# A change to a kernel

A Trainium2 kernel in raw Bass. Each change is traced through the code before it is run; then its result is given, and at the end why.

## The inputs

From the reference program:

~~~python
D_MODEL = 1024
BATCH = 1
SEQ = 2048
DEPTH = 1
DEC_BATCH = 8
DEC_SEQ = 8
PAST_LEN = 16384
PAGE_SIZE = 128
N_MEM = 256
MIX_WIDTH = 2 * D_MODEL
ML_WIDTH = D_MODEL
ML_HEADS = 4
ML_HEAD_DIM = ML_WIDTH // ML_HEADS
CONV_CH = D_MODEL // 2
CONV_K = 3
XA_WIDTH = D_MODEL // 2
XA_HEADS = 4
XA_HEAD_DIM = XA_WIDTH // XA_HEADS
CHUNK = 64
EPS = 1e-6
IN_SIZES = [ML_WIDTH] * 5 + [ML_HEADS, ML_HEADS] + [CONV_CH] * 4 + [XA_WIDTH] * 2
IN_COLS = sum(IN_SIZES)
kernel_name = "hybrid_mlstm_shortconv_memxattn_step"
_drawn_inputs = setup_inputs
def setup_inputs(seed: int = 0) -> dict:
    key = jax.random.key(seed)
    ks = jax.random.split(key, 20)
    nrm = jax.random.normal
    f32 = jnp.float32
    x_prompt = nrm(ks[0], (BATCH, SEQ, D_MODEL), f32)
    x_sample = nrm(ks[1], (DEC_BATCH, DEC_SEQ, D_MODEL), f32)
    state_mlstm_C = 0.05 * nrm(ks[2], (DEPTH, DEC_BATCH, ML_HEADS, ML_HEAD_DIM, ML_HEAD_DIM), f32)
    state_mlstm_n = 0.5 * nrm(ks[3], (DEPTH, DEC_BATCH, ML_HEADS, ML_HEAD_DIM), f32)
    state_mlstm_m = jax.random.uniform(ks[4], (DEPTH, DEC_BATCH, ML_HEADS), f32, 0.0, 4.0)
    state_conv = 0.5 * nrm(ks[5], (DEPTH, DEC_BATCH, CONV_K - 1, CONV_CH), f32)
    cache_mem_k = nrm(ks[6], (DEPTH, DEC_BATCH, N_MEM, XA_HEADS, XA_HEAD_DIM), f32)
    cache_mem_v = nrm(ks[7], (DEPTH, DEC_BATCH, N_MEM, XA_HEADS, XA_HEAD_DIM), f32)
    mem_prompt = nrm(ks[8], (BATCH, N_MEM, D_MODEL), f32)
    g_norm = 1.0 + 0.05 * nrm(ks[9], (DEPTH, D_MODEL), f32)
    w_in = nrm(ks[10], (DEPTH, D_MODEL, IN_COLS), f32) * D_MODEL ** -0.5
    forget_bias = jnp.tile(jnp.linspace(3.0, 6.0, ML_HEADS, dtype=f32), (DEPTH, 1))
    b_if = jnp.concatenate([0.1 * nrm(ks[11], (DEPTH, ML_HEADS), f32),
                            forget_bias + 0.1 * nrm(ks[12], (DEPTH, ML_HEADS), f32)], axis=-1)
    g_head = 1.0 + 0.05 * nrm(ks[13], (DEPTH, ML_WIDTH), f32)
    conv_w = nrm(ks[14], (DEPTH, CONV_K, CONV_CH), f32) * CONV_K ** -0.5
    conv_b = 0.02 * nrm(ks[15], (DEPTH, CONV_CH), f32)
    g_mem = 1.0 + 0.05 * nrm(ks[16], (DEPTH, D_MODEL), f32)
    w_mem_kv = nrm(ks[17], (DEPTH, D_MODEL, 2 * XA_WIDTH), f32) * D_MODEL ** -0.5
    w_out = nrm(ks[18], (DEPTH, MIX_WIDTH, D_MODEL), f32) * MIX_WIDTH ** -0.5
    g_final = 1.0 + 0.05 * nrm(ks[19], (D_MODEL,), f32)
    return {"x_prompt": x_prompt, "x_sample": x_sample,
            "state_mlstm_C": state_mlstm_C, "state_mlstm_n": state_mlstm_n,
            "state_mlstm_m": state_mlstm_m, "state_conv": state_conv,
            "cache_mem_k": cache_mem_k, "cache_mem_v": cache_mem_v,
            "mem_prompt": mem_prompt,
            "g_norm": g_norm, "w_in": w_in, "b_if": b_if, "g_head": g_head,
            "conv_w": conv_w, "conv_b": conv_b, "g_mem": g_mem, "w_mem_kv": w_mem_kv,
            "w_out": w_out, "g_final": g_final}
def setup_inputs(seed=0):
    import zlib
    import numpy as np
    out = dict(_drawn_inputs(seed))
    spreads = {}
    factors = {'g_head': 2.912, 'conv_b': 8.0, 'cache_mem_k': 3.737, 'cache_mem_v': 2.917}
    for name, (base, spread) in spreads.items():
        noise = np.random.default_rng([zlib.crc32(name.encode()), seed]).standard_normal(out[name].shape)
        drawn = base * np.exp(spread * noise) if base else spread * noise
        out[name] = __import__('jax').numpy.asarray(drawn.astype(out[name].dtype))
    for name, factor in factors.items():
        out[name] = (out[name] * factor).astype(out[name].dtype)
    return out
~~~

## The kernel

This version passes the check below. Parts that the changes do not touch are left out, as marked.

~~~python
from contextlib import ExitStack
import concourse.bass as bass
from concourse import mybir
F32 = mybir.dt.float32
F32R = mybir.dt.float32r
ALU = mybir.AluOpType
ACT = mybir.ActivationFunctionType
AX = mybir.AxisListType
P = 128
D = 1024
KD = D // P
T = 2048
# ... lines 13 to 15 left out
NT = T // P
# ... lines 17 to 27 left out
KM = 8
SQ = 32
# ... lines 30 to 37 left out
def wait(eng, sem, value):
    if isinstance(value, int) and value <= 0:
        return
    eng.wait_ge(sem, value)
def layer(nc, x_prompt, x_sample, st_C, st_n, st_m, st_conv, mem_k, mem_v, mem_prompt,
# ... lines 43 to 46 left out
    with ctx:
        S, X, M = (Semaphores(nc, stage) for stage in ("proj", "attend", "recur"))
# ... lines 49 to 53 left out
        w = dict(
            qk=dram("scr_qk", (16, P, TT)), xa=dram("scr_xa", (8, P, TT)), vo=dram("scr_vo", (16, P, TS)), vob=dram("scr_vob", (3, T // SQ, SQ, SQ, SQ)), z=dram("scr_z", (8, P, TT)),
# ... lines 56 to 64 left out
        def overlay(at, name, shape, dt=F32):
# ... lines 66 to 69 left out
        last_y = overlay(0, "last_y", [P, 2, KM, P], F32R)
# ... lines 71 to 76 left out
        yh, yl = (overlay(137216 + 4 * D * i, name, [P, KM, P], F32R) for i, name in enumerate(("out_yh", "out_yl")))
# ... lines 78 to 97 left out
        wmh, wml = sb(ctx, "wm_h", [P, KM, D], F32R), sb(ctx, "wm_l", [P, KM, D], F32R)
# ... lines 99 to 116 left out
PASS = 2 * HALF
# ... lines 118 to 125 left out
    at = a - PASS * s
# ... lines 127 to 150 left out
def pair_weights(w_in, kind, i):
    rows = w_in[0].rearrange("(k p) n -> p k n", p=P)
    if kind in ("u", "cv"):
        first, second = {"u": (1, 2), "cv": (0, 3)}[kind]
        return [(slice(P * j, P * (j + 1)), rows[:, :, COL_CV + a * CC + P * i:COL_CV + a * CC + P * (i + 1)])
                for j, a in enumerate((first, second))]
    at = FIRST_COLUMN[kind] + 2 * P * i
    return [(slice(0, 2 * P), rows[:, :, at:at + 2 * P])]
# ... lines 159 to 166 left out
class Counts:
    def __init__(self):
# ... lines 169 to 173 left out
        for s, kind, i in JOBS:
# ... lines 175 to 184 left out
            if kind == "gate":
# ... lines 186 to 188 left out
                continue
# ... lines 190 to 197 left out
            elif kind in ("u", "cv"):
# ... lines 199 to 211 left out
def project(nc, block, S, X, sb, bank, ident, w, xf, convw, wstage, xh, xl, rows, junk, raw, work, yh, yl, columns, x_prompt, x_sample,
# ... lines 213 to 254 left out
    th = (work[:, 0:PASS], work[:, PASS + 2:2 * PASS + 2])
# ... lines 256 to 270 left out
    def moved(u):
        return sum(1 if x < 2 else len(pieces(0, x - 2)) for x in range(u + 1))
# ... lines 273 to 293 left out
        s, at = q // UNITS_A_PASS, place(q) - after
        return at // EVERY if s < PASSES - 1 and at >= 0 and at % EVERY == 0 and at // EVERY < 6 else None
    def dest(q, n):
        s, kind, i = JOBS[q]
        c = slice(PASS * s, PASS * (s + 1))
        to, at = {"qk": (w["qk"], 2 * i), "z": (w["z"], 2 * i),
                  "qx": (w["xa"], 2 * i), "zx": (w["xa"], 4 + 2 * i), "cv": (w["yc"], i)}[kind]
        return to[at + n, :, c]
    def store_squares(sp, q, n, sem):
        s, kind, i = JOBS[q]
        f, made = 2 * (i % 4) + n, stage[:, CN.pair[q] % 2, n, :]
        groups = (min(T, PASS * (s + 1)) - PASS * s) // SQ
        to = w["vob"][("v", "o", "qk").index(kind), PASS // SQ * s:PASS // SQ * s + groups]
        for b in range(4):
            sp.dma_start(to[:, :, 4 * f + b, :].rearrange("g i j -> i g j"),
                         made[SQ * b:SQ * (b + 1), 0:SQ * groups].rearrange("p (g j) -> p g j", j=SQ)).then_inc(sem, 16)
        if s == PASSES - 1 and kind != "qk":
            sp.dma_start(w["vo"][8 * (kind == "o") + f], made[:, SQ * groups:PASS]).then_inc(sem, 16)
# ... lines 312 to 321 left out
    def tile_pieces(s, i):
        return sum(len(pieces(x + 1, j)) for x in range(s + 1) for j in range(6) if (x, j) <= (s, i))
    @block.sync
    def _(sp):
# ... lines 326 to 358 left out
        def store(q):
# ... lines 360 to 370 left out
            for n in stored_rows(kind)[::-1]:
                if kind in ("z", "zx"):
                    sp.wait_ge(S["post"], CN.posted[q][0] + 2 - n)
                elif kind == "cv":
# ... lines 375 to 385 left out
        def load_x(q):
            i = turned_tile(q, LOADS)
            if i is not None:
# ... lines 389 to 397 left out
                for f in range(4):
                    sp.dma_start(x_squares(n)[SQ * f:SQ * (f + 1)].rearrange("p k (g c) -> p k g c", c=SQ),
                                 rows.rearrange("(g r) (k f c) -> f r k g c", r=SQ, f=4, c=SQ)[f]).then_inc(S["x_squares_loaded"], 16)
        def spread_rate(q):
            i = turned_tile(q, RATES)
            if i is not None:
# ... lines 404 to 408 left out
            if i is not None:
# ... lines 410 to 472 left out
        def conv_weight(q):
            k = (q - G - 1) // 6
            if q > G and (q - G) % 6 == 1 and k < 4:
                wait(sp, S["wc_low"], k)
                sp.dma_start(wstage[:, :], w_out[0, (KM + k) * P:(KM + k + 1) * P, :]).then_inc(S["wstage_loaded"], 16)
# ... lines 478 to 513 left out
    def _(pool):
# ... lines 515 to 546 left out
        def rstd(q):
            i = turned_tile(q, SQUARES)
            if i is None:
# ... lines 550 to 558 left out
            c = slice(i, i + 1)
# ... lines 560 to 582 left out
    def _(pe):
# ... lines 584 to 677 left out
        for q in range(N):
            if JOBS[q][1] == "gate":
# ... lines 680 to 682 left out
                continue
# ... lines 684 to 706 left out
    def _(act):
        def w_high(q, b):
# ... lines 709 to 715 left out
            act.activation(halves(q, b)[0], source(q, b), ACT.Copy).then_inc(S["w_high"], 1)
        def x_high(q, b):
            if first_of_pass(q):
# ... lines 719 to 722 left out
                act.activation(xh[:, b], xf[:, b], ACT.Copy).then_inc(S["x_high"], 1)
        def evacuate(q, i):
# ... lines 725 to 728 left out
            if i in (0, 1, 2, 4):
# ... lines 730 to 735 left out
                act.activation(snap[:, n, :], g if n == 1 else b, ACT.Copy).then_inc(S["snap"], 1)
# ... lines 737 to 745 left out
        def tanh(q, n):
# ... lines 747 to 751 left out
            dst = thc[:, :] if kind == "cv" else th[n]
# ... lines 753 to 770 left out
        def gate_chain(q):
# ... lines 772 to 782 left out
            if at == 24:
                act.wait_ge(S["columns_turned"], 1)
                for n, name in enumerate(("gc", "wsc", "emc")):
                    act.activation(columns[name][:, :, :], bank[6][:, n * R96:n * R96 + H * NT].rearrange("p (h c) -> p h c", h=H),
                                   ACT.Copy).then_inc(S["columns_made"], 1)
                act.wait_ge(S["gate_set"], 7)
                for j in range(4):
                    rows = slice(32 * j, 32 * j + DT)
                    act.activation(columns["sg"][rows], bank[7][rows, 0:24].rearrange("p (n i h) -> p n i h", n=3, i=2),
                                   ACT.Copy).then_inc(S["columns_made"], 1)
        def small_back(q):
            if q == 3:
                act.wait_ge(S["small_turned"], 1)
                act.activation(small[:, :], bank[7][:, 0:88], ACT.Copy).then_inc(S["small_ready"], 1)
                act.activation(work[:, 2104:2112], bank[7][:, 0:8], ACT.Copy).then_inc(S["small_ready"], 1)
            if q == G + 19:
                act.wait_ge(S["states_turned"], 1)
                act.activation(crow, bank[7][0:72, 0:P], ACT.Copy).then_inc(S["crow_ready"], 1)
        def conv_weight(q):
            at = q - G - 4
            if at >= 0 and at % 6 == 0 and at // 6 < 4:
                k = at // 6
                act.wait_ge(S["wstage_loaded"], 16 * (k + 1))
                act.activation(wch[:, k, :], wstage[:, :], ACT.Copy).then_inc(S["wc_high"], 1)
        def square_tile(q):
            i = turned_tile(q, SQUARES)
            if i is None:
# ... lines 810 to 822 left out
        def square_rows(u):
            n, c = row_count(u), slice(u, u + 1)
# ... lines 825 to 829 left out
        def first_high(b):
# ... lines 831 to 835 left out
            act.activation(xh[:, b], xf[:, b], ACT.Copy).then_inc(S["x_high"], 1)
# ... lines 837 to 846 left out
        def memory_out(q, i):
            if q == 0 and i == 3:
                act.wait_ge(S["wkv_used"], KD)
                act.wait_ge(S["rstd_ready"], 2)
                for n in range(4):
                    act.activation(kvs[:, n, :], bank[4 + n][:, :], ACT.Copy, scale=rs1[:, n // 2:n // 2 + 1]).then_inc(S["kv_copied"], 1)
# ... lines 853 to 858 left out
            if q == 1 and i == 0:
                for st in range(2):
                    act.wait_ge(S["key_turned"], st + 1)
                    act.activation(mkT[:, :, st * P:(st + 1) * P], bank[4 + st].ap().rearrange("p (h s) -> p h s", h=H),
                                   ACT.Copy).then_inc(S["mkT_ready"], 1)
                act.wait_ge(S["mkT_ready"], 2)
                act.dma_start(w["mkT"], mkT).then_inc(S["mkT_stored"], 16)
        def next_stage(q, i):
            if q != N - 1:
                return
            if i == 1:
                act.wait_ge(X["first_inputs"], 48)
                act.activation(yh[:, 0:4, :], yc0, ACT.Copy).then_inc(X["cv_high"], 1)
# ... lines 872 to 896 left out
    def _(dve):
# ... lines 898 to 923 left out
        def gated(q, n):
# ... lines 925 to 927 left out
            dve.scalar_tensor_tensor(c, th[n], 1.0, c, ALU.add, ALU.mult).then_inc(S["post"], 1)
# ... lines 929 to 1053 left out
        def turn_squares(q):
            i = turned_tile(q, TURNS)
            if i is None:
# ... lines 1057 to 1065 left out
        def scale_rows(q, kh):
            i = turned_tile(q, SCALES)
            if i is None:
# ... lines 1069 to 1081 left out
        def norm_rows(u):
            n, c = row_count(u), slice(u, u + 1)
# ... lines 1084 to 1175 left out
def load_gates(sp, w, br, t, sem):
    c = slice(t * P, (t + 1) * P)
    sp.dma_start(br[t % 2][:, 0, :, :], w["negr"][:, c].partition_broadcast(P)).then_inc(sem, 16)
    sp.dma_start(br[t % 2][:, 1, :, :], w["a"][:, c].partition_broadcast(P)).then_inc(sem, 16)
def load_squares(sp, w, n, tile, t, sem):
    g = P // SQ
# ... lines 1182 to 1184 left out
def attend(nc, block, before, S, overlay, bank, w, ident, raw, work, convw, area, nT, mask, smask, kv, late_w, res, yh, yl, wmh, wml, gh,
# ... lines 1186 to 1216 left out
    at = {job: n for n, job in enumerate(jobs)}
# ... lines 1218 to 1228 left out
    def cols(t):
        return slice(t * P, t * P + width(t))
# ... lines 1231 to 1233 left out
    def _(sp):
# ... lines 1235 to 1264 left out
        for t in range(NT):
# ... lines 1266 to 1268 left out
            for n in range(2):
                k = 2 * (t - WM_FIRST) + n
                if 0 <= k < KM:
# ... lines 1272 to 1278 left out
            if t == WM_FIRST + KM // 2:
# ... lines 1280 to 1304 left out
    def _(pe):
# ... lines 1306 to 1337 left out
        def weigh_values(n):
            kind, t = jobs[n]
            pe.wait_ge(S["pT_ready"], 2 * n + 2)
            wait(pe, S["xa_gated"], sum(k == "t" for k, _ in jobs[:n]))
            wait(pe, S["s_pv_copied"], sum(k == "s" for k, _ in jobs[:n]))
# ... lines 1343 to 1370 left out
        def out_conv(t, halves=(0, 1)):
            pe.wait_ge(S["cv_split"], t + 1)
            for k in range(4):
                for n in halves:
                    if k == 0:
                        wait(pe, S["res_added"], 2 * (t - 1) + n + 1)
                    out, c = bank[OUT[n]][:, :], slice(512 * n, 512 * (n + 1))
# ... lines 1378 to 1383 left out
        def out_xa(t):
            pe.wait_ge(S["xa_split"], t + 1)
            for n in range(2):
                for k in range(4, KM):
                    if t == 0 and n == 0:
                        pe.wait_ge(S["wx_low"], k - 3)
                    out, c = bank[OUT[n]][:, :], slice(512 * n, 512 * (n + 1))
                    pe.matmul(out, yh[:, k, :], wxh[k][:, c], start=False, stop=False)
                    pe.matmul(out, yh[:, k, :], wxl[k][:, c], start=False, stop=False)
                    m = pe.matmul(out, yl[:, k, :], wxh[k][:, c], start=False, stop=(k == KM - 1))
# ... lines 1394 to 1427 left out
    def _(act):
        def wx_high(k):
            act.wait_ge(S[f"wx_loaded{(k - 4) // 2}"], 32)
            act.activation(wxh[k], late_weights(raw)[:, k - 4, :], ACT.Copy).then_inc(S["wx_high"], 1)
        def conv_high(t):
            if t < TILES:
                wait(act, S[f"yc_loaded{t % 2}"], 16 * ((t + 1) // 2))
                wait(act, S["cv_used"], t)
                act.activation(yh[:, 0:4, 0:width(t)], yc[t % 2][:, :, 0:width(t)], ACT.Copy).then_inc(S["cv_high"], 1)
        def xa_high(t):
# ... lines 1438 to 1442 left out
            act.activation(yh[:, 4:8, 0:width(t)], xst[:, :, :] if t < NT else sy[:, :, :], ACT.Copy).then_inc(S["xa_high"], 1)
# ... lines 1444 to 1451 left out
        def p_back(n):
            wait(act, S["pv_summed"], sum(k == "t" for k, _ in jobs[:n]))
            wait(act, S["s_pv_summed"], sum(k == "s" for k, _ in jobs[:n]))
            for i in range(2):
                act.wait_ge(S["p_turned"], 2 * n + i + 1)
                act.activation(pT[:, 2 * i:2 * i + 2, :, :],
                               bank[TURN[i]].ap().rearrange("p (h s t) -> p h s t", h=2, s=2), ACT.Copy).then_inc(S["pT_ready"], 1)
        def load_keys(b):
# ... lines 1460 to 1463 left out
            for j in range(4):
                act.dma_start(ksq[SQ * j:SQ * (j + 1), b % 4, :].rearrange("p (h i c) -> p h i c", h=H, c=SQ),
                              mem_k[0, b, :, :, SQ * j:SQ * (j + 1)].rearrange("(i r) h c -> r h i c", r=SQ)
                              ).then_inc(S[f"s_K_loaded{b % 4}"], 16)
        def wm_high(k):
            if 0 <= k < KM:
# ... lines 1470 to 1472 left out
                act.activation(wmh[:, k, :], wst[k % 2], ACT.Copy, scale=gh[:, k:k + 1]).then_inc(S["wm_high"], 1)
# ... lines 1474 to 1484 left out
        for t in range(TILES):
# ... lines 1486 to 1494 left out
            for n in todo:
# ... lines 1496 to 1498 left out
                else:
# ... lines 1500 to 1502 left out
                    act.activation(pvs.rearrange("p j e -> p (j e)"), bank[PV][:, :], ACT.Copy).then_inc(S["s_pv_copied"], 1)
            if t == 0:
                load_keys(0)
                act.wait_ge(S["s_n_turned"], 1)
                act.activation(nT[:, :, :], bank[SPARE][:, 0:2 * DB * H].rearrange("p (d r) -> p d r", d=2),
                               ACT.Copy).then_inc(S["s_n_copied"], 1)
    @block.vector
    def _(dve):
# ... lines 1511 to 1516 left out
        def wm_low(k):
            if 0 <= k < KM:
# ... lines 1519 to 1526 left out
        def turn_keys(b):
            if not 0 <= b < DB:
                return
            dve.wait_ge(S[f"s_K_loaded{b % 4}"], 64 * (b // 4 + 1))
            dve.transpose(KT[:, b, :, :].rearrange("p h s -> p (h s)"), ksq[:, b % 4, :]).then_inc(S["s_KT_ready"], 1)
# ... lines 1532 to 1559 left out
        def gate_samples(i):
            dve.wait_ge(S["s_pv_turned"], i + 1)
            for j in range(4):
                c = slice((4 * i + j) * DT, (4 * i + j + 1) * DT)
                dve.scalar_tensor_tensor(sy[:, :, c], bank[SPARE].ap().rearrange("p (j h x) -> p j h x", j=4, h=H)[:, j, :, 0:DT],
                                         0.5, sxa[:, 4:8, c], ALU.mult, ALU.mult).then_inc(S["s_gated"], 1)
        def add(t):
            r = slice(0, width(t))
            dve.wait_ge(S[f"x_loaded{t % 2}"], 16 * (t // 2 + 1))
            for n in range(2):
                c = slice(512 * n, 512 * (n + 1))
# ... lines 1571 to 1583 left out
        for t in range(TILES):
# ... lines 1585 to 1593 left out
            turn_keys(t - 2)
# ... lines 1595 to 1616 left out
def front_of(t):
    return t // 2 if t % 2 == 0 and t // 2 < UNITS else None
def back_of(t):
    return t // 2 if t > 0 and t % 2 == 1 and t // 2 < UNITS else None
def recur(nc, block, before, S, overlay, bank, w, ident, raw, last_y, work, wide, syhl, area, nT, mask, smask, columns, late_w, res, yh, yl,
# ... lines 1622 to 1626 left out
    SQUARES_FROM = 2
# ... lines 1628 to 1630 left out
    th = [th0, wide[:, 0:1024]]
    qs = wide[:, 1024:2048].rearrange("p (f t) -> p f t", f=8)
    kw = [a.rearrange("p (h d) -> p h d", h=H) for a in (wide[:, 2048:3072], overlay(22560, "m_kw1", [P, D])[:, :])]
    kb = overlay(18464, "m_kb", [P, D])
# ... lines 1635 to 1643 left out
    sy = work[:, 1024:1536].rearrange("p (f t) -> p f t", f=8)
    nrow = work[0:DB * H, 1536:1792]
    skw = work[:, 1792:2048].rearrange("p (d x) -> p d x", d=2)
    oss, oms, osl = work[:, 2064:2081], work[:, 2081:2098], work[:, 2098:2102]
    so, gf = overlay(8224, "m_s_o", [P, 2, HD]), overlay(10272, "m_gf", [P, D])
    acc = (overlay(46080, "m_acc0", [P, D]), overlay(50176, "m_acc1", [P, D]), overlay(14368, "m_acc2", [P, D]))
    few = overlay(32768, "m_few", [P, 64])
    half, den, rden, ssq, msq, rinv, coef = (few[:, H * i:H * (i + 1)] for i in range(7))
    sden, srden, sssq, smsq, srinv, scoef = (few[:, 28 + i:29 + i] for i in range(6))
    ones_of, ors = few[:, 34:38], few[:, 38:38 + TILES]
    skp = overlay(33024, "m_s_kp", [P, 2, 2, P])
    sv = overlay(35584, "m_s_v", [P, 2, HE])
    sgc, swsc, semc = (columns["sg"][:, n] for n in range(3))
    syh, syl = syhl[:, :, 0, :], syhl[:, :, 1, :]
# ... lines 1658 to 1667 stand in the diff
        return 8 * t + units_before(t)
    def units_before(t):
        return sum(back_of(x) is not None for x in range(t))
    def unit_loads(u):
        if u == 0:
            return S["first_unit_loaded"], 16 * UNIT_LOADS
        return S[f"unit_loaded{u % 2}"], 16 * UNIT_LOADS * ((u + 1) // 2)
    def states_loaded(u):
        return S[f"states_loaded{u % 2}"], 32 * (u // 2 + 1)
    def load_states(dma, u):
        (i, h), p = unit(u), u % 2
        for d in range(2):
            at = slice(d * P, (d + 1) * P)
            dma.dma_start(sC[p][:, :, d, 0:HD], st_C[0, 4 * i:4 * i + 4, h, at, :].rearrange("b p e -> p b e")).then_inc(states_loaded(u)[0], 16)
    def load_vo(dma, u, parts):
        i, h = unit(u)
        cs = slice(SG * i, SG * (i + 1))
# ... lines 1685 to 1687 left out
    def load_keys(dma, u):
        (i, h), p = unit(u), u % 2
        c = slice(T + SG * i, T + SG * (i + 1))
# ... lines 1691 to 1693 left out
    def load_rest(dma, u):
        (i, h), p = unit(u), u % 2
        c, sem = slice(T + SG * i, T + SG * (i + 1)), unit_loads(u)[0]
# ... lines 1697 to 1712 left out
    def _(sp):
        def early(t):
            if t >= NT:
                return
            p, c = t % 2, slice(t * P, (t + 1) * P)
            if t >= 2:
                sp.wait_ge(S["st_summed"], t - 1)
                wait(sp, S["qs_ready"], 4 * (t - 2))
                sp.dma_start(qk[:, p, :, :], w["qk"][:, :, c].rearrange("f p t -> p f t")).then_inc(S[f"qk_loaded{p}"], 16)
                sp.wait_ge(S["nm_ready"], t - 1)
            if t >= 2:
                load_gates(sp, w, br, t, S[f"br_loaded{p}"])
        def values(t):
            if 0 < t < NT:
                sp.wait_ge(S["v_ready"], 2 * t)
                load_squares(sp, w, 0, vo[:, 0, :], t, S["v_loaded"])
        def out_gates(t):
            if 0 < t < NT:
                sp.wait_ge(S["o_turned"], t)
                load_squares(sp, w, 1, vo[:, 1, :], t, S["o_loaded"])
# ... lines 1733 to 1738 stand in the diff
                sp.wait_ge(S["y_split"], 2 * t)
                load_rows(sp, w, "z", z, t, S["z_loaded"])
        def residual(s):
            if s < TILES:
                p, t = s % ACC, s
                wait(sp, S[f"y_stored{p}"], 16 * (s // ACC))
                sp.dma_start(acc[p][:, :], w["acc"][t * P:(t + 1) * P, :]).then_inc(S[f"acc_loaded{p}"], 16)
        def store_unit(u):
            (i, h), p = unit(u), u % 2
            sp.wait_ge(S["s_C_updated"], 4 * (u + 1))
            for d in range(2):
                at = slice(d * P, (d + 1) * P)
                sp.dma_start(C_sample[0, 4 * i:4 * i + 4, h, at, :].rearrange("b p e -> p b e"),
                             sC[p][:, :, d, 0:HD]).then_inc(S[f"s_stored{p}"], 16)
# ... lines 1753 to 1785 left out
        for t in range(NT):
# ... lines 1787 to 1789 left out
            if back_of(t - 1) is not None:
                store_unit(back_of(t - 1))
# ... lines 1792 to 1798 left out
            if back_of(t - 1) is not None:
                load_unit(sp, back_of(t - 1) + 2)
# ... lines 1801 to 1807 left out
        for n in range(2):
            c = slice(512 * n, 512 * (n + 1))
# ... lines 1810 to 1815 left out
    def _(pool):
# ... lines 1817 to 1847 left out
            n = out.shape[1]
            pool.tensor_tensor(out, ms, half[:, 0:n], ALU.pow).then_inc(S[done], 1)
        def out_norm(t):
            power("out_squared", t + 1, oss[:, t:t + 1], oms[:, t:t + 1], ors[:, t:t + 1], 1.0 / D, "out_rstd")
        def half_norm(t, squared, begun, mean, done):
            pool.wait_ge(S[squared], 1)
            pool.tensor_scalar(oms[:, t:t + 1], oss[:, t:t + 1], 1.0 / D, EPS, ALU.mult, ALU.add).then_inc(S[begun], 1)
            pool.wait_ge(S[mean], 1)
            pool.tensor_tensor(ors[:, t:t + 1], osl[:, 2 * (NT - t) + 1:2 * (NT - t) + 2], half[:, 0:1], ALU.pow).then_inc(S[done], 1)
        ahead(0)
        pool.wait_ge(before["acc_stored0"], 16 * 8)
        pool.wait_ge(S["nm_ready"], 1)
        pool.memset(res[TS:P, 0, :], 0.0).then_inc(S["rows_cleared"], 1)
        pool.wait_ge(S["rows_cleared"], 1)
        pool.wait_ge(before["cv_used"], TILES)
        pool.wait_ge(before["qk_loaded"], 32)
        pool.wait_ge(S["set"], 3)
        for t in range(NT):
            ahead(t + 1)
            power("squares_ready", 4 * t + 4, ssq[:, :], msq[:, :], rinv[:, :], 0.25 / HD, "rinv_ready")
            if back_of(t) is not None:
                power("s_squared", back_of(t) + 1, sssq[:, :], smsq[:, :], srinv[:, :], 0.25 / HD, "s_rinv_ready")
            if front_of(t) is not None:
# ... lines 1871 to 1876 stand in the diff
    @block.tensor
    def _(pe):
        def turn_keys(t):
            p = t % 2
            if t == 0:
                pe.wait_ge(before["qk_loaded"], 32)
                pe.wait_ge(before["exp_ready"], 4 * (NT + 2))
                pe.wait_ge(before["pT_ready"], 2 * (NT + 2))
            wait(pe, S["t1_ready"], 4 * t)
            wait(pe, S["den_ready"], t)
            wait(pe, S["s_C_updated"], 4 * units_before(t))
            for i in range(8):
                m = pe.transpose(bank[1 + i // 4][:, (i % 4) * P:(i % 4 + 1) * P], qk[:, p, 8 + i, :], ident[:, :])
                if i % 4 == 3:
                    m.then_inc(S["k_turned"], 1)
# ... lines 1892 to 1898 left out
                    m = pe.matmul(bank[0][:, h * P:(h + 1) * P], qk[:, p, 8 + 2 * h + d, :], qk[:, p, 2 * h + d, :],
                                  start=(d == 0), stop=(d == 1))
            m.then_inc(S["st_summed"], 1)
        def numerators(t):
            p = t % 2
            pe.wait_ge(S["v_ready"], 2 * t + 2)
            pe.wait_ge(S["sw_ready"], t + 1)
            if t == 0:
                pe.wait_ge(S["ones"], 2)
            if t >= SQUARES_FROM:
                pe.wait_ge(S["t1_ready"], 4 * t)
                pe.wait_ge(S["den_ready"], t)
                wait(pe, S["s_C_updated"], 4 * units_before(t))
            for h in range(H):
# ... lines 1913 to 1920 stand in the diff
                    for d in range(2):
                        pe.matmul(num, qs[:, 2 * h + d, :], C[:, h, d, :], start=(d == 0), stop=False)
                pe.matmul(num, sw[:, h, :], v1[p][:, h, :], start=(t == 0), stop=True).then_inc(S["num_summed"], 1)
        def update(t, j):
            wait(pe, S["C_updated"], updates_before(t) + j - 1)
            if j == 1:
                wait(pe, S["s_y_out"], 2 * units_before(t))
                if back_of(t) is not None:
                    pe.wait_ge(S["s_t1_ready"], back_of(t) + 1)
                    pe.wait_ge(S["s_den_copied"], back_of(t) + 1)
            out = bank[DC[j % 2]][:, 0:HE]
            if j < 8:
                h, d = j // 2, j % 2
                if d == 0:
# ... lines 1935 to 1941 left out
        def unit_update(t, u):
            pe.wait_ge(S["t1_ready"], 4 * t + 4)
            pe.wait_ge(S["den_ready"], t + 1)
            for d in range(2):
                for b in range(4):
                    r = slice(32 * b, 32 * b + 32)
# ... lines 1948 to 1950 left out
        def out_part(s, g):
            t, n, k = s, g // KM, g % KM
# ... lines 1953 to 1955 left out
            if k == 0:
                if s:
                    pe.wait_ge(S["res_added"], 2 * (s - 1) + n + 1)
                else:
                    pe.wait_ge(before["res_added"], LAST_X - 1 + n)
                    pe.wait_ge(before["wm_low"], KM)
            out, c = bank[OUT[n]][:, :], slice(512 * n, 512 * (n + 1))
            pe.matmul(out, h[:, k, :], wmh[:, k, c], start=(k == 0), stop=False)
            pe.matmul(out, h[:, k, :], wml[:, k, c], start=False, stop=False)
            m = pe.matmul(out, l[:, k, :], wmh[:, k, c], start=False, stop=(k == KM - 1))
            if k == KM - 1:
                m.then_inc(S["out_summed"], 1)
        def out_samples():
            pe.wait_ge(S["s_y_split"], 1)
            for n in range(2):
                for k in range(KM):
                    y, c = syhl[:, k, :, :].rearrange("p a t -> p (a t)"), slice(512 * n, 512 * (n + 1))
                    pe.matmul(bank[SOUT[n]][:, :], y, wmh[:, k, c], start=(k == 0), stop=False)
                    m = pe.matmul(bank[SOUT[n]][:, :], y, wml[:, k, c], start=False, stop=(k == KM - 1))
# ... lines 1975 to 1980 left out
        def last_group(g):
# ... lines 1982 to 1984 left out
            out, c = bank[OUT[n]][:, :], slice(512 * n, 512 * (n + 1))
# ... lines 1986 to 1996 left out
        def turn_y(t):
            pe.wait_ge(S["y_ready"], 4 * t + 4)
            wait(pe, S["s_C_updated"], 4 * units_before(min(t + 1, NT - 1)))
            if front_of(t) is not None:
                pe.wait_ge(S["s_vo_ready"], front_of(t) + 1)
            for i in range(8):
                m = pe.transpose(bank[3 + i // 4][:, (i % 4) * P:(i % 4 + 1) * P],
                                 th[t % 2][:, i * P:(i + 1) * P], ident[:, :])
                if i % 4 == 3:
                    m.then_inc(S["y_turned"], 1)
# ... lines 2007 to 2045 left out
        turn_keys(0)
# ... lines 2047 to 2049 left out
        for t in range(NT):
            numerators(t)
            u = back_of(t)
            parts = list(range(16)) if t else []
            if u is not None:
# ... lines 2055 to 2059 left out
                if t == NT - 1:
                    out_part(t - 1, 8)
                    out_part(t - 1, 9)
                    turn_y(t)
                    out_part(t - 1, 10)
                    out_part(t - 1, 11)
                    pe.wait_ge(S["y_gated"], 2 * t + 2)
                unit_update(t, u)
                for g in range(12 if t == NT - 1 else 8, 16):
                    out_part(t - 1, g)
            else:
                for j in range(8):
                    update(t, j)
                    if j == 6 and front_of(t) is not None:
                        unit_turn_vo(front_of(t))
                    for g in parts[2 * j:2 * j + 2]:
                        out_part(t - 1, g)
                    if t == 0 and j < 4:
                        last_group(4 + j)
            if t + 1 < NT:
                if t + 1 < SQUARES_FROM:
                    turn_keys(t + 1)
                scores(t + 1)
            if u is not None:
# ... lines 2084 to 2090 stand in the diff
            if g == 7:
                turn_n()
                out_samples()
            if g == 9:
                fold_samples(0)
            if g == 10:
                fold_samples(1)
    @block.scalar
    def _(act):
        def weights(t):
            if t >= NT:
                return
            act.wait_ge(S["nm_ready"], t + 1)
            for h in range(H):
                act.activation(nm[:, h, :], nm[:, h, :], ACT.Exp, bias=gc[:, h, t:t + 1]).then_inc(S["w_ready"], 1)
        def keys(t):
            if t >= NT:
                return
            if t >= SQUARES_FROM:
                act.wait_ge(S["keys_turned"], t - SQUARES_FROM + 1)
                for h in range(H):
                    act.activation(kw[t % 2][:, h, :], kw[t % 2][:, h, :], ACT.Copy, scale=wsc[:, h, t:t + 1]).then_inc(S["kw_ready"], 1)
# ... lines 2113 to 2115 left out
            for h in range(H):
                act.wait_ge(S["k_turned"], 2 * t + h // 2 + 1)
                act.activation(kw[t % 2][:, h, :], bank[1 + h // 2][:, (h % 2) * HD:(h % 2 + 1) * HD], ACT.Copy,
                               scale=wsc[:, h, t:t + 1]).then_inc(S["kw_ready"], 1)
        def squares(t):
# ... lines 2121 to 2123 left out
            for h in range(H):
                act.wait_ge(S["t1_ready"], 4 * t + h + 1)
                wait(act, S["squares_ready"], 4 * t + h)
                act.activation(th[1 - p][:, 0:HD], th[p][:, h * HD:(h + 1) * HD], ACT.Square,
                               scale=rden[:, h:h + 1], accum_out=ssq[:, h:h + 1]).then_inc(S["squares_ready"], 1)
        def out_square(s):
            act.wait_ge(S["res_added"], 2 * s + 2)
            wait(act, S["out_squared"], s)
            act.activation(th[1 - s % 2], acc[s % ACC][:, :], ACT.Square, accum_out=oss[:, s:s + 1]).then_inc(S["out_squared"], 1)
# ... lines 2133 to 2137 left out
        def unit_vo_back(u):
            p = u % 2
            act.wait_ge(S["s_vo_turned"], u + 1)
            if u == 0:
                act.wait_ge(before["out_summed"], LAST_X)
            wait(act, S["s_y_turned"], u - 1)
            act.activation(sv[:, p, 0:HD], bank[3][:, 0:HD], ACT.Copy).then_inc(S["s_v_ready"], 1)
            act.activation(so[:, p, :], bank[3][:, HD:2 * HD], ACT.Tanh, scale=0.5).then_inc(S["s_vo_ready"], 1)
        def y_high(t):
            if t == 0:
                act.wait_ge(before["out_summed"], LAST_X)
            elif t < NT - 1:
                act.wait_ge(S["out_summed"], 2 * t)
            else:
                act.wait_ge(S["qs_ready"], 4 * (NT - 2))
                act.wait_ge(S["st_summed"], NT - 1)
# ... lines 2154 to 2159 stand in the diff
        def unit_front(u):
            (i, h), p = unit(u), u % 2
            if u == 0:
                act.wait_ge(S["s_gates_loaded"], 16)
            act.wait_ge(S["s_nm_ready"], u + 1)
            wait(act, S["s_sw_ready"], u)
            act.activation(sW[:, :], snm[:, :], ACT.Exp, bias=sgc[:, i, h:h + 1]).then_inc(S["s_w_ready"], 1)
            act.wait_ge(S["s_front"], u + 1)
            act.activation(skw[:, :, :], bank[SPARE][:, 0:2 * P].rearrange("p (d x) -> p d x", d=2), ACT.Copy,
                           scale=swsc[:, i, h:h + 1]).then_inc(S["s_kw_ready"], 1)
        def unit_square(u):
            act.wait_ge(S["s_den_ready"], u + 1)
            act.wait_ge(S["s_t1_ready"], u + 1)
            wait(act, S["s_rinv_ready"], u)
            act.wait_ge(S["squares_ready"], 4 * (2 * u + 2))
            act.activation(th[0][:, 0:HD], so[:, u % 2, :], ACT.Square, scale=srden[:, :],
# ... lines 2176 to 2178 left out
        gates(0)
        for t in range(NT):
            u = back_of(t)
            weights(t + 1)
            if t >= 2:
                out_square(t - 2)
                act.wait_ge(S["out_squared"], t - 1)
            squares(t)
            if u is not None:
                unit_square(u)
                act.wait_ge(S["s_squared"], u + 1)
            else:
                act.wait_ge(S["squares_ready"], 4 * t + 4)
            gates(t + 1)
# ... lines 2193 to 2198 stand in the diff
            if t >= 2:
                store(t - 2)
        out_square(NT - 2)
        act.wait_ge(S["s_y_out"], 2 * UNITS)
        act.activation(syh, sy, ACT.Copy).then_inc(S["s_y_high"], 1)
        act.wait_ge(S["s_n_back"], 1)
        act.activation(nrow[:, :], bank[SPARE][:DB * H, 0:HD], ACT.Copy).then_inc(S["s_n_out"], 1)
        store(NT - 2)
        def last_square(n):
            act.wait_ge(S["res_added"], 2 * (NT - 1) + n + 1)
            to = (oss[:, NT - 1:NT], osl[:, 2:3])[n]
            act.activation(th[0][:, 512 * n:512 * (n + 1)], acc[(NT - 1) % ACC][:, 512 * n:512 * (n + 1)], ACT.Square,
                           accum_out=to).then_inc(S["last_squared"], 1)
        last_square(0)
        for n in range(2):
            act.wait_ge(S["s_folded"], n + 1)
            to = (oss[0:TS, NT:TILES], osl[0:TS, 0:1])[n]
            act.activation(th[1][0:TS, 512 * n:512 * (n + 1)], bank[FOLD[n]][0:TS, :], ACT.Square,
                           accum_out=to).then_inc(S["s_out_squared"], 1)
        last_square(1)
        for n in range(2):
            c = slice(512 * n, 512 * (n + 1))
# ... lines 2221 to 2225 left out
    def _(dve):
# ... lines 2227 to 2243 left out
        def last_add(n):
# ... lines 2245 to 2247 left out
            c = slice(512 * n, 512 * (n + 1))
# ... lines 2249 to 2257 left out
        def add(s, halves=(0, 1)):
            dve.wait_ge(S[f"acc_loaded{s % ACC}"], 16 * (s // ACC + 1))
            for n in halves:
                c = slice(512 * n, 512 * (n + 1))
                dve.wait_ge(S["out_summed"], 2 * s + n + 1)
                dve.tensor_tensor(acc[s % ACC][:, c], acc[s % ACC][:, c], bank[OUT[n]][:, :], ALU.add).then_inc(S["res_added"], 1)
        def add_samples():
            dve.wait_ge(S[f"acc_loaded{NT % ACC}"], 16 * (NT // ACC + 1))
            for n in range(2):
                c = slice(512 * n, 512 * (n + 1))
                dve.wait_ge(S["s_out_summed"], n + 1)
                dve.tensor_tensor(acc[NT % ACC][:, c], acc[NT % ACC][:, c], bank[SOUT[n]][:, :], ALU.add).then_inc(S["s_res_added"], 1)
        def half_mean(t, squared, begun, mean):
            at = 2 * (NT - t)
            dve.wait_ge(S[begun], 1)
            dve.wait_ge(S[squared], 2)
            dve.scalar_tensor_tensor(osl[:, at + 1:at + 2], osl[:, at:at + 1], 1.0 / D, oms[:, t:t + 1], ALU.mult,
                                     ALU.add).then_inc(S[mean], 1)
        def final_norm(s):
            if s == 0:
                dve.wait_ge(S["gf_loaded"], 16)
            dve.wait_ge(S["out_rstd"], s + 1)
            dve.scalar_tensor_tensor(acc[s % ACC][:, :], acc[s % ACC][:, :], ors[:, s:s + 1], gf[:, :],
# ... lines 2281 to 2289 stand in the diff
            for i in range(2):
                dve.wait_ge(S["y_high"], 2 * t + i + 1)
                high, low = (a[:, 4 * i:4 * i + 4, :] for a in split_y(t))
                dve.tensor_tensor(low, z[:, 4 * i:4 * i + 4, :], high.bitcast(F32), ALU.subtract).then_inc(S["y_split"], 1)
        def turn_v(t, a):
            if t >= NT:
                return
            if t == 0:
                dve.wait_ge(before["wm_low"], KM)
            dve.wait_ge(S["v_loaded"], 16 * (t + 1))
            wait(dve, S["dC_summed"], updates_before(t - 2) + 8 if t >= 2 else 0)
            dve.transpose(v1[t % 2][:, 2 * a:2 * a + 2, 0:HD],
                          vo[:, 0, 512 * a:512 * (a + 1)].rearrange("p (h e) -> p h e", h=2)).then_inc(S["v_ready"], 1)
        def turn_keys(t):
            if not SQUARES_FROM <= t < NT:
                return
            dve.wait_ge(S["kb_loaded"], 16 * (t - SQUARES_FROM + 1))
            dve.wait_ge(S["dC_summed"], updates_before(t - 2) + 8)
            dve.transpose(kw[t % 2], kb[:, :].rearrange("p (h d) -> p h d", h=H)).then_inc(S["keys_turned"], 1)
        def turn_o(t):
            if t >= NT:
                return
# ... lines 2312 to 2318 stand in the diff
            dve.wait_ge(S["o_turned"], t + 1)
            for h in range(H):
                dve.wait_ge(S["num_summed"], 4 * t + h + 1)
                ch.step(dve.tensor_copy(den[:, h:h + 1], bank[1 + h][:, HD:HE]))
                o = th[p][:, h * HD:(h + 1) * HD]
                dve.scalar_tensor_tensor(o, o, 1.0, bank[1 + h][:, 0:HD], ALU.add, ALU.mult).then_inc(S["t1_ready"], 1)
            ch.sync()
            wait(dve, S["squares_ready"], 4 * t)
            ch.step(dve.scalar_tensor_tensor(rden[:, :], den[:, :], -1.0, den[:, :], ALU.mult, ALU.max))
            ch.sync()
            ch.step(dve.tensor_tensor(den[:, :], rden[:, :], emc[:, :, t], ALU.max))
            ch.sync()
            dve.reciprocal(rden[:, :], den[:, :]).then_inc(S["den_ready"], 1)
        def update(t, j):
            dve.wait_ge(S["dC_summed"], updates_before(t) + j + 1)
            if j == 8:
                (i, h), p = unit(back_of(t)), back_of(t) % 2
# ... lines 2336 to 2338 left out
                dve.tensor_tensor(n_of(back_of(t)), n, bank[DC[0]][:, 0:8].rearrange("p (d b) -> p b d", d=2),
                                  ALU.add).then_inc(S["C_updated"], 1)
                return
            c, decay = C[:, j // 2, j % 2, :], wcb[:, (j // 2) * NT + t:(j // 2) * NT + t + 1]
            if t == 0:
                dve.tensor_copy(c, bank[DC[j % 2]][:, 0:HE]).then_inc(S["C_updated"], 1)
                return
            dve.scalar_tensor_tensor(c, c, decay, bank[DC[j % 2]][:, 0:HE], ALU.mult, ALU.add).then_inc(S["C_updated"], 1)
        def second_half(t):
            p = t % 2
            dve.wait_ge(S["rinv_ready"], t + 1)
            dve.wait_ge(S["den_ready"], t + 1)
            ch.step(dve.scalar_tensor_tensor(coef[:, :], rden[:, :], 0.25, rinv[:, :], ALU.mult, ALU.mult))
            ch.sync()
            dve.wait_ge(S["t1_ready"], 4 * t + 4)
# ... lines 2354 to 2359 stand in the diff
        def unit_update(u):
            (i, h), p = unit(u), u % 2
            dve.wait_ge(S["s_dC_summed"], u + 1)
            for b in range(4):
                c = sC[p][:, b, :, 0:HD]
                dve.scalar_tensor_tensor(c, c, swcb[:, h, 4 * i + b:4 * i + b + 1],
                                         bank[1 + b].ap().rearrange("p (d e) -> p d e", d=2), ALU.mult,
                                         ALU.add).then_inc(S["s_C_updated"], 1)
        def unit_weights(u):
            dve.wait_ge(*unit_loads(u))
            dve.tensor_copy(sC[u % 2][:, :, :, HD], n_of(u)).then_inc(S["s_n_set"], 1)
            dve.wait_ge(S["s_kw_ready"], u + 1)
            dve.wait_ge(S["s_w_ready"], u + 1)
            wait(dve, S["s_num_summed"], u)
            dve.scalar_tensor_tensor(ssw[:, :], bank[SPARE][:, 2 * P:2 * P + SG], K_SCALE, sW[:, :],
# ... lines 2375 to 2388 left out
        def unit_second_half(u):
            p = u % 2
            dve.wait_ge(S["s_rinv_ready"], u + 1)
# ... lines 2392 to 2402 left out
                                  sz[:, u % 2, d, :].rearrange("p (j t) -> p j t", j=4), ALU.mult).then_inc(S["s_y_out"], 1)
        turn_v(0, 0)
        turn_v(0, 1)
        score_weights(0)
        turn_o(0)
        dve.wait_ge(before["s_n_copied"], 1)
        for t in range(NT):
            u = back_of(t)
            if t >= 2:
                add(t - 2)
            first_half(t)
            if u is not None:
                unit_first_half(u)
            for j in range(8):
# ... lines 2417 to 2429 stand in the diff
                y_gate(t)
                y_low(t)
                unit_second_half(u)
                unit_update(u)
                add(t - 1, (1,))
                unit_y_gate(u)
                break
            if u is not None:
                update(t, 8)
                unit_update(u)
                unit_second_half(u)
            turn_o(t + 1)
            score_weights(t + 1)
            if front_of(t) is not None:
                unit_weights(front_of(t))
            if u is not None:
# ... lines 2446 to 2451 left out
        final_norm(NT - 2)
# ... lines 2453 to 2456 left out
        for n in range(2):
            c = slice(512 * n, 512 * (n + 1))
# ... lines 2459 to 2462 left out
        dve.wait_ge(S["out_rstd"], NT)
        for n in range(2):
            c = slice(512 * n, 512 * (n + 1))
# ... lines 2466 to 2483 left out
~~~

## The check

Each version is built for the chip and then run in the instruction-level simulator with its race detector on. The run must end, and the outputs must be finite and agree with the reference within bounds. A version can fail by a data race, a semaphore race, a deadlock, NaN or inf, wrong values, a read of memory that it has not written, or a refusal by the build. The simulator fills memory that was never written with NaN and refuses most reads of bytes that still belong to an earlier tile.

## Change 1, to the kernel above

~~~diff
--- before.py
+++ after.py
@@ -1658,10 +1658,20 @@
     fold = kb[:, 0:TS]
     late_h, late_l = late_w
     LAST_X = 2 * TILES
+    ysq = kb[:, :].rearrange("p (k f t) -> p k f t", f=4, t=SQ)
+    IN_BLOCKS = range(1, NT - 1)
+    BLOCKS = [(a, f) for a in range(4) for f in range(4)]
+    ACT_MOVES, POOL_MOVES = BLOCKS[:8], BLOCKS[8:]
     OUT, SPARE, DC = (6, 7), 5, (0, 5)
     SOUT, FOLD = (1, 2), (3, 4)
     def unit(u):
         return u // 4, u % 4
+    def y_blocks(t):
+        return len(BLOCKS) * len(range(IN_BLOCKS.start, t))
+    def y_moved(t, a, f):
+        return th[t % 2].rearrange("p (k x) -> p k x", k=KM)[SQ * f:SQ * (f + 1), :, SQ * a:SQ * (a + 1)]
+    def turned_by_pe(t):
+        return 2 * sum(x not in IN_BLOCKS for x in range(t))
     def split_y(t):
         return (last_y[:, 0], last_y[:, 1]) if t == NT - 1 else (yh[:, :, :], yl[:, :, :])
     def updates_before(t):
@@ -1733,6 +1743,7 @@
         def key_squares(t):
             if SQUARES_FROM <= t < NT:
                 wait(sp, S["keys_turned"], t - SQUARES_FROM)
+                wait(sp, S["y_moved"], y_blocks(t - 1))
                 load_squares(sp, w, 2, kb[:, :], t, S["kb_loaded"])
         def gates(t):
             if 0 < t < NT:
@@ -1871,6 +1882,10 @@
                 ahead_unit(front_of(t))
             if t >= 2:
                 out_norm(t - 2)
+            if t in IN_BLOCKS:
+                pool.wait_ge(S["y_squared"], t)
+                for a, f in POOL_MOVES:
+                    pool.tensor_copy(y_moved(t, a, f), ysq[SQ * a:SQ * (a + 1), :, f, :]).then_inc(S["y_moved"], 1)
         out_norm(NT - 2)
         half_norm(NT, "s_out_squared", "s_out_begun", "s_out_mean", "s_out_rstd")
         half_norm(NT - 1, "last_squared", "last_begun", "last_mean", "out_rstd")
@@ -1913,8 +1928,10 @@
                 if h < 2:
                     if t < SQUARES_FROM:
                         pe.wait_ge(S["kw_ready"], 4 * t + 2 * h + 2)
-                else:
-                    wait(pe, S["y_gated"], 2 * (t - 1) + h - 1)
+                elif t == 1:
+                    pe.wait_ge(S["y_gated"], h - 1)
+                elif h == 2:
+                    wait(pe, S["s_vo_ready"], sum(front_of(x) is not None for x in range(t)))
                 num = bank[1 + h][:, 0:HE]
                 if t:
                     pe.wait_ge(S["qs_ready"], 4 * (t - 1) + h + 1)
@@ -2084,7 +2101,7 @@
                 unit_turn_y(t, u)
             if front_of(t) is not None:
                 unit_front(t, front_of(t))
-            if t < NT - 1:
+            if t < NT - 1 and t not in IN_BLOCKS:
                 turn_y(t)
         for g in range(16):
             out_part(NT - 1, g)
@@ -2154,6 +2171,10 @@
             for i in range(2):
                 act.wait_ge(S["y_gated"], 2 * t + i + 1)
                 act.activation(split_y(t)[0][:, 4 * i:4 * i + 4, :], z[:, 4 * i:4 * i + 4, :], ACT.Copy).then_inc(S["y_high"], 1)
+        def y_moves(t):
+            act.wait_ge(S["y_squared"], t)
+            for a, f in ACT_MOVES:
+                act.activation(y_moved(t, a, f), ysq[SQ * a:SQ * (a + 1), :, f, :], ACT.Copy).then_inc(S["y_moved"], 1)
         def store(s):
             act.wait_ge(S["out_ready"], s + 1)
             act.dma_start(tile_rows(y_prompt[0], s), acc[s % ACC][:, :]).then_inc(S[f"y_stored{s % ACC}"], 16)
@@ -2193,6 +2214,8 @@
             if front_of(t) is not None:
                 unit_vo_back(front_of(t))
             keys(t + 1)
+            if t in IN_BLOCKS:
+                y_moves(t)
             if front_of(t) is not None:
                 unit_front(front_of(t))
             y_high(t)
@@ -2281,9 +2304,16 @@
                                      ALU.mult, ALU.mult).then_inc(S["out_ready"], 1)
         def y_gate(t):
             dve.wait_ge(S["z_loaded"], 16 * (t + 1))
+            if t in IN_BLOCKS:
+                dve.wait_ge(S["y_moved"], y_blocks(t + 1))
+                for i in range(2):
+                    zi, c = z[:, 4 * i:4 * i + 4, :], slice(512 * i, 512 * (i + 1))
+                    dve.tensor_tensor(zi, th[t % 2][:, c].rearrange("p (f t) -> p f t", f=4), zi,
+                                      ALU.mult).then_inc(S["y_gated"], 1)
+                return
             for i in range(2):
                 zi = z[:, 4 * i:4 * i + 4, :]
-                dve.wait_ge(S["y_turned"], 2 * t + i + 1)
+                dve.wait_ge(S["y_turned"], turned_by_pe(t) + i + 1)
                 dve.tensor_tensor(zi, bank[3 + i].ap().rearrange("p (f t) -> p f t", f=4), zi,
                                   ALU.mult).then_inc(S["y_gated"], 1)
         def y_low(t):
@@ -2312,7 +2342,7 @@
             dve.wait_ge(S["th_ready"], t + 1)
             wait(dve, S["squares_ready"], 4 * t)
             wait(dve, S["s_squared"], units_before(t))
-            wait(dve, S["y_turned"], 2 * (t - 1))
+            wait(dve, S["y_gated"], 2 * (t - 1))
             dve.transpose(th[t % 2], vo[:, 1, :]).then_inc(S["o_turned"], 1)
         def first_half(t):
             p = t % 2
@@ -2354,6 +2384,9 @@
             for h in range(H):
                 y = th[p][:, h * HD:(h + 1) * HD]
                 dve.tensor_scalar(y, y, coef[:, h:h + 1], None, ALU.mult).then_inc(S["y_ready"], 1)
+        def turn_y(t):
+            dve.wait_ge(S["y_ready"], 4 * t + 4)
+            dve.transpose(kb[:, :], th[t % 2]).then_inc(S["y_squared"], 1)
         def n_of(u):
             i, h = unit(u)
             return nT.ap().rearrange("p d (b h) -> p b d h", h=H)[:, 4 * i:4 * i + 4, :, h]
@@ -2417,13 +2450,23 @@
                 update(t, j)
                 if j in (1, 3):
                     turn_v(t + 1, j // 2)
+                if t in IN_BLOCKS:
+                    if j == 5:
+                        turn_keys(t + 1)
+                        second_half(t)
+                    if j == 6:
+                        turn_y(t)
+                    if j == 7 and t >= 2:
+                        final_norm(t - 2)
+                    continue
                 if j == 6:
                     turn_keys(t + 1)
                 if j == 5 and t >= 2:
                     final_norm(t - 2)
                 if j in (4, 5) and t == 0:
                     last_add(j - 4)
-            second_half(t)
+            if t not in IN_BLOCKS:
+                second_half(t)
             if t == NT - 1:
                 update(t, 8)
                 add(t - 1, (0,))
~~~

### Trace

1. Hunks in order.
- Adds `ysq` (view of `kb` as k=8, f=4, t=32), `IN_BLOCKS` = 1..14, 16 `BLOCKS` split 8 to ACT, 8 to Pool, and the helpers `y_blocks`, `y_moved`, `turned_by_pe`.
- SP `key_squares`: extra wait on `y_moved` before loading `kb`.
- Pool: 8 copies `ysq` to `th[t%2]` after `y_squared`, each incrementing `y_moved`.
- PE `numerators`: the `y_gated` wait for banks 3, 4 is kept only for t=1; otherwise h=2 waits on `s_vo_ready`.
- PE `turn_y` only for t=0 and t=15.
- ACT `y_moves`: 8 copies, each incrementing `y_moved`.
- ACT calls `y_moves` after `keys(t+1)`.
- DVE `y_gate`: reads `th` after `y_moved`; the PE path is recounted with `turned_by_pe`.
- DVE `turn_o`: waits `y_gated` in place of `y_turned`.
- DVE `turn_y`: 32×32 transpose of `th[t%2]` into `kb`, increments `y_squared`.
- DVE loop reordered for t in `IN_BLOCKS`.

2. Values. After the block transpose, `kb[32a+i, 128k+32f+j] = th[32a+j, 128k+32f+i]`. The move writes `th[32f+i, 128k+32a+j] = ysq[32a+i, k, f, j] = old th[32a+j, 128k+32f+i]`. That is the full 128×128 transpose of slice k, with feature on the partition and token on the column, the layout PE gave in `bank[3+i]`. The 16 pairs (a, f) cover all of `th`. No new buffer is allocated.

3. Operand legality. Each move reads 32 partitions starting at 32a and writes 32 starting at 32f, all in SBUF, so Pool touches no PSUM. With `BLOCKS` ordered by a, ACT takes a=0,1 and Pool takes a=2,3. Pool thus reads partitions 64–127 and writes any of the four quadrants. The Trainium skill page "GPSIMD Engine Reference" states that each core works on its own 16 partitions for ordinary compute. Whether the build accepts a Pool `tensor_copy` or an ACT Copy with different start partitions, the Trainium skill does not say; this remains an open risk of refusal. The `y_gate` inputs `th` and `z` both start at partition 0.

4. Counts. `y_squared` reaches t after `turn_y(t)` for t=1..14, which matches `wait_ge(S["y_squared"], t)`. `y_blocks(t)` = 16(t−1) for t≥1, so `y_gate(1)` waits 16 and `y_gate(14)` waits 224 = 14×16. `turned_by_pe(0)`=0 and `turned_by_pe(15)`=2; PE gives 2 per `turn_y`, so waits 1, 2 and 3, 4 are reachable.

5. Can different increments meet a `y_moved` wait? Two engines increment it. The waits are at multiples of 16. Moves of tile t+1 need `y_squared ≥ t+1`, and DVE issues `turn_y(t+1)` after `y_gate(t)`, whose wait at 16t has passed. No increment of tile t+1 can therefore fill tile t's count. SP's waits are at the same totals and reached by the same increments.

6. `kb` written by DVE `turn_y(t)` against ACT/Pool reads of tile t−1: DVE waited `y_moved ≥ 16(t−1)` in `y_gate(t−1)`, which orders them. Against DVE's own `turn_keys(t+1)` read at j=5: between the two stand `second_half(t)`, `update(t, 6)` and `dve.wait_ge(S["y_ready"], 4*t+4)`, a wait on later instructions of the same strict-FIFO queue. The read of `kb` is ordered ahead of the overwrite.

7. `kb` written by the SP DMA. `key_squares(T)` waits `keys_turned ≥ T−2` and `y_moved ≥ y_blocks(T−1)` = 16(T−2), that is, the moves of tiles 1..T−2. `turn_keys(T)` runs in DVE iteration T−1 at j=5, before `turn_y(T−1)` at j=6. The sequence on `kb` is: moves(T−2), load(T), `turn_keys(T)`, `turn_y(T−1)`, moves(T−1), load(T+1). T=2 waits 0, T=3 waits 16, T=15 waits 208. `turn_y(T−1)` follows the `kb_loaded` wait in `turn_keys(T)`. The buffer is handed over correctly at each stage.

8. Does the new SP wait block in a cycle? Load(T) now needs moves(T−2), which need DVE iteration T−2 up to j=6, ACT up to `keys(T−1)` and Pool up to `out_norm(T−4)`. If SP issues `key_squares(T)` ahead of a load that these need, the queue hangs. The SP loop body is left out, so the place of the call cannot be read. The existing wait `keys_turned ≥ T−2` already held SP until `turn_keys(T−1)` in DVE iteration T−2, then at j=6; the new wait extends it only to shortly after.

9. ACT and Pool order. ACT iteration t: `keys(t+1)` needs `keys_turned ≥ t` (DVE j=5), `y_moves(t)` needs DVE j=6, `y_high(t)` needs `y_gate(t)`. `unit_vo_back` stands before them and needs PE's `unit_turn_vo`, issued after PE `update(t, 6)`, which waits `C_updated` from DVE j=4, ahead of `turn_y`. `second_half(t)` at j=5 needs `rinv_ready` from Pool, which needs ACT `squares(t)`, which needs `first_half(t)`; all come earlier. Pool's `out_norm(t−2)` needs `out_squared` from ACT, early in the iteration, and feeds `final_norm(t−2)` at j=7. On odd t, Pool's `s_squared` needs `unit_first_half(u)`, before j=0. `ahead_unit` has its body left out. The printed waits form no cycle.

10. `th[t%2]` writers. The moves follow `turn_y(t)`'s read through `y_squared`. ACT `squares(t+1)` and `out_square(t−1)` write `th[t%2]` as scratch in iteration t+1; ACT has passed `y_high(t)`, waiting `y_gated ≥ 2t+2`, which follows all 16 moves and DVE's reads. `unit_square` writes `th[0]` on odd t, where moves go to `th[1]`; the previous tile's `th[0]` is covered by `y_high(t−1)`. `turn_o(t)` waits `y_gated ≥ 2(t−1)`, which is `y_gate(t−2)`, the last DVE reader of `th[t%2]`; for t=2 that gate also waited on PE's `y_turned`. The head of `gates` on ACT is left out.

11. Banks 3 and 4 after the removed `y_gated` wait. DVE reads them in `y_gate` only at t=0 (covered for `numerators(1)` by waits 1 and 2) and t=15 (last). For t≥2, reads in `first_half(t−1)` are covered by `t1_ready ≥ 4t` and `den_ready ≥ t`, and `unit_update` by `s_C_updated`. ACT's reads of `bank[3]` in `unit_vo_back` are covered by `s_vo_ready`: t=2 waits 1 only if `front_of(0)`=0 counts, and it does; t=3 waits 2. The removed PE `turn_y` also waited `s_C_updated` and `y_ready`. `numerators(t+1)` repeats the first with `units_before(t+1)`. `numerators(1)` lacks those waits but follows the kept `turn_y(0)`. `unit_turn_vo` writes `bank[3]` at j=6 under waits that are left out.

12. Hang pattern on DVE: no new instruction has two SBUF inputs in different quadrants, so none opens that case.

13. Weighing. No fault follows from the printed lines. The riskiest new access is the SP load into `kb` while ACT and Pool read `ysq`, closed by `wait(sp, S["y_moved"], y_blocks(t - 1))`. Remaining risks: a build refusal of the cross-quadrant Pool copy (step 3), an SP-order hang (step 8), a race that relied on the removed PE waits (step 11). The forecast is a pass.

Verdict before the run: it passes the check (chance of passing: 62 in 100).

### Result

The version failed with a data race.

~~~text
RaceCondition: Serialization hazard (Pool instruction with Q7 core 4 reading SBUF partitions 64-79 then Pool instruction with Q7 core 0 reading SBUF partitions 64-79): the earlier instruction is Pool instruction #567 and engine Pool is only synchronized with Pool instructions through #566 when the current instruction issues; two Q7 cores both reading, or both writing, the same 16 SBUF partitions at the same time can corrupt data and hang the Pool engine (seen on trn2 hardware). Make the Pool engine wait for the earlier instruction's completion before it issues the current one.
Earlier instruction:
I-22458 :  PL TensorTensor wait:S[pool_step_recur]>=3 out=[dt.float32@m_few_set+32:[[64, 128], [1, 1]]] in=[dt.float32@m_few_set+31:[[64, 128], [1, 1]], dt.float32@m_few_set:[[64, 128], [1, 1]]] op=AluOpType.pow  update:S[s_rinv_ready_recur]++1
Current instruction:
I-22460 :  PL TensorCopy wait:S[y_squared_recur]>=1 out=[dt.float32@m_wide_set+64:[[8192, 32], [128, 8], [1, 32]]] in=[dt.float32@m_kb_set+65536:[[1024, 32], [128, 8], [1, 32]]]  update:S[y_moved_recur]++1
~~~

## Trying a fix

Instruction #567 is the `pow` in unit 0's `power` call in Pool iteration 1: `s_rinv_ready` is its increment, and it spans 128 partitions, so core 4 reads 64-79. The current instruction is the first new Pool copy. Its input starts at 65536/1024 = 64 and cores count from there, so core 0 reads 64-79. `y_squared` covers the tile's `rinv_ready`, not this later `pow`. The added `POOL_MOVES` loop set it off. From t=2, `out_norm(t - 2)` is the last full-height instruction. The same slip stands behind the loop: the next iteration's 128-partition instructions follow the copies unwaited. A repair must wait before and after; between copies cores 0 and 1 keep the same groups. Moving blocks to other quadrants would not separate all reads and writes.

~~~diff
--- before.py
+++ after.py
@@ -1884,7 +1884,12 @@
                 out_norm(t - 2)
             if t in IN_BLOCKS:
+                if t >= 2:
+                    pool.wait_ge(S["out_rstd"], t - 1)
+                else:
+                    pool.wait_ge(S["s_rinv_ready"], 1)
                 pool.wait_ge(S["y_squared"], t)
                 for a, f in POOL_MOVES:
                     pool.tensor_copy(y_moved(t, a, f), ysq[SQ * a:SQ * (a + 1), :, f, :]).then_inc(S["y_moved"], 1)
+                pool.wait_ge(S["y_moved"], y_blocks(t + 1))
         out_norm(NT - 2)
         half_norm(NT, "s_out_squared", "s_out_begun", "s_out_mean", "s_out_rstd")
~~~

Before the copies, `s_rinv_ready` 1 or `out_rstd` t-1 names the last Pool instruction issued. Behind them, `y_moved` at 16t includes all eight Pool copies. The latter also holds Pool for ACT's eight; those need only Pool work already issued, so no cycle shows in the printed lines. The left-out bodies of `gates` and `ahead_unit` leave some doubt, as does a race in banks 3 and 4 or `kb` that the first fault hid. A pass is likelier than not. Chance of passing: 77 in 100.

The patched version passed the check.

The run confirms the cause at the copies; no chip ran it. The fault is cured with surplus order: `y_moved` at 16t also holds Pool for ACT's eight copies. "A repair must wait before and after" is too strong: ACT could take every block. "follow the copies unwaited" guesses at left-out `ahead`; `power` likely waits already through `squares_ready`, `y_high` and `y_gate`. "Between copies cores 0 and 1 keep the same groups" is loose: the groups change with `a` and `f`, but each group of 16 partitions stays with the same core, so no wait is needed there. Neither the waits before the copies nor the wait behind them ran alone.

## Why change 1 failed

The message gives the deciding rule: two Q7 cores must not both read, or both write, the same 16 partitions at once, even in different tensors. The Trainium skill page "GPSIMD Engine Reference" adds that consecutive Pool instructions are no barrier between cores. Before the change, the printed Pool instructions in the loop started at partition 0, and `pool.memset(res[TS:P, 0, :], 0.0)` stood between waits on `nm_ready` and `rows_cleared`. By the message, a chip can corrupt data or hang.

The trace in hindsight. Step 3 had the fact: "Pool thus reads partitions 64–127 and writes any of the four quadrants." It treated this only as an "open risk of refusal", which the build did not bear out, and left aside the cited page's warning that consecutive Pool instructions do not order the cores. Step 9 checked Pool's neighbours for cycles only: "On odd t, Pool's `s_squared` needs `unit_first_half(u)`". No step asked whether the preceding `pow` had completed when the shifted copy issued. The printed loop shows that `pool.wait_ge(S["y_squared"], t)` is the sole wait between the last `pow` and the copies, and DVE waits on `s_rinv_ready` only after `turn_y(t)`. Step 13 ranked the `kb` load as riskiest and left this hazard off its list of remaining risks, so its "No fault follows from the printed lines" is false. Its forecast of a pass was refuted by the run. Step 5's counts recount correctly, and the patched version passed with `y_moved` still incremented by two engines. The runs showed no second fault.

To carry over. When a Pool instruction is added, count its cores from the start partition of each operand, and compare its reads with the reads, and its writes with the writes, of the Pool instructions before and after it. Where a group of 16 partitions passes from one core to another, the earlier instruction must be known complete before the later one issues. A wait on another engine's semaphore gives that only if the increment is itself ordered after the earlier instruction's completion.
